# A change to a kernel

A Trainium2 kernel in Tile for eight cores. Each change is traced through the code before it is run; then its result is given, and at the end why.

## The inputs

From the reference program:

~~~python
D_MODEL = 1024
BATCH = 1
SEQ = 512
DEPTH = 1
CHUNK = 64
HEAD_DIM = 64
SWA_Q_HEADS = 8
SWA_KV_HEADS = 2
SWA_WINDOW = 128
WINDOW_CHUNKS = SWA_WINDOW // CHUNK
SWA_BLOCK = 128
FOX_HEADS = 4
SB_HEADS = 4
ATTN_BLOCK = 128
MIX_HEADS = SWA_Q_HEADS + FOX_HEADS + SB_HEADS
MIX_WIDTH = MIX_HEADS * HEAD_DIM
A_Q = SWA_Q_HEADS * HEAD_DIM
A_KV = SWA_KV_HEADS * HEAD_DIM
B_W = FOX_HEADS * HEAD_DIM
C_W = SB_HEADS * HEAD_DIM
IN_SPLITS = (A_Q, A_KV, A_KV, B_W, B_W, B_W, FOX_HEADS, C_W, C_W, C_W)
IN_WIDTH = A_Q + 2 * A_KV + 3 * B_W + FOX_HEADS + 3 * C_W
N_EXPERTS = 32
TOP_K = 4
D_EXPERT = D_MODEL
SWIGLU_LIMIT = 7.0
SWIGLU_ALPHA = 1.702
EXPERT_BLOCK = 256
EPS = 1e-5
kernel_name = "hybrid_chunk_causal_swa_fox_stickbreak_moe"
_drawn_inputs = setup_float32
def setup_float32(seed: int = 0) -> dict:
    key = jax.random.key(0)
    ks = jax.random.split(key, 20)
    nrm = lambda k, shape, s: jax.random.normal(k, shape, jnp.float32) * s
    d = D_MODEL
    return {
        "x": nrm(ks[0], (BATCH, SEQ, d), 1.0),
        "c": nrm(ks[1], (BATCH, d), 1.0),
        "norm1_gain": 1.0 + nrm(ks[2], (DEPTH, d), 0.05),
        "norm2_gain": 1.0 + nrm(ks[3], (DEPTH, d), 0.05),
        "ada_w": nrm(ks[4], (DEPTH, d, 6 * d), 0.5 * d ** -0.5),
        "ada_b": nrm(ks[5], (DEPTH, 6 * d), 0.02),
        "w_in": nrm(ks[6], (DEPTH, d, IN_WIDTH), d ** -0.5),
        "attn_sinks": nrm(ks[7], (DEPTH, SWA_Q_HEADS), 1.0),
        "forget_bias": 1.0 + nrm(ks[8], (DEPTH, FOX_HEADS), 0.5),
        "mix_out_gain": 1.0 + nrm(ks[9], (DEPTH, MIX_WIDTH), 0.05),
        "w_out": nrm(ks[10], (DEPTH, MIX_WIDTH, d), MIX_WIDTH ** -0.5),
        "router_w": nrm(ks[11], (DEPTH, d, N_EXPERTS), d ** -0.5),
        "router_b": nrm(ks[12], (DEPTH, N_EXPERTS), 0.01),
        "expert_w_gate_up": nrm(ks[13], (DEPTH, N_EXPERTS, d, 2 * D_EXPERT), d ** -0.5),
        "expert_b_gate_up": nrm(ks[14], (DEPTH, N_EXPERTS, 2 * D_EXPERT), 0.02),
        "expert_w_down": nrm(ks[15], (DEPTH, N_EXPERTS, D_EXPERT, d), D_EXPERT ** -0.5),
        "expert_b_down": nrm(ks[16], (DEPTH, N_EXPERTS, d), 0.02),
        "final_gain": 1.0 + nrm(ks[17], (d,), 0.05),
    }
def setup_float32(seed=0):
    import zlib
    import numpy as np
    out = dict(_drawn_inputs(seed))
    spreads = {}
    factors = {'attn_sinks': 64.0,
     'mix_out_gain': 2.738,
     'router_b': 12.698,
     'expert_b_gate_up': 8.0,
     'expert_b_down': 21.518}
    for name, (base, spread) in spreads.items():
        noise = np.random.default_rng([zlib.crc32(name.encode()), seed]).standard_normal(out[name].shape)
        drawn = base * np.exp(spread * noise) if base else spread * noise
        out[name] = __import__('jax').numpy.asarray(drawn.astype(out[name].dtype))
    for name, factor in factors.items():
        out[name] = (out[name] * factor).astype(out[name].dtype)
    return out
def setup_inputs():
    return {k: jnp.asarray(v).astype(jnp.bfloat16) for k, v in setup_float32(0).items()}
~~~

## The kernel

This version passes the check below. Parts that the changes do not touch are left out, as marked.

~~~python
import concourse.bass as bass
import concourse.tile as tile
from concourse import mybir
BF = mybir.dt.bfloat16
F32 = mybir.dt.float32
I32 = mybir.dt.int32
ALU = mybir.AluOpType
ACT = mybir.ActivationFunctionType
AXX = mybir.AxisListType.X
AXES = ("core_a", "core_b", "hbm")
GROUPS = [list(range(8))]
EPS = 1e-5
NEG = -1.0e30
C0 = 96
C1 = 128
NE = 32
HW = 1056
def input_shard_spec():
    return {
        "ada_w": (None, None, AXES),
        "ada_b": (None, AXES),
    }
def kernel(tc, ins, outs):
    nc = tc.nc
    out = outs[0]
    V, S, P, T = nc.vector, nc.scalar, nc.gpsimd, nc.tensor
    ds = bass.ds
    def bc(ap, shape):
        return ap.broadcast_to(shape)
    def mid(ap, n):
        return ap.unsqueeze(1).broadcast_to([ap.shape[0], n, ap.shape[1]])
    def last(ap, n):
        return ap.unsqueeze(2).broadcast_to([ap.shape[0], ap.shape[1], n])
    from contextlib import ExitStack
    with ExitStack() as es:
        con = es.enter_context(tc.sbuf_pool(name="con", bufs=1))
        wt = es.enter_context(tc.sbuf_pool(name="wt", bufs=7))
# ... lines 38 to 43 left out
        def ps(shape, dt=F32, tag="ps"):
            cnt[0] += 1
            return pools["p"].tile(shape, dt, name=f"ps{cnt[0]}", tag=tag)
        def ct(shape, dt, name):
            return con.tile(shape, dt, name=name)
        ET = mybir.EngineType
        ALL = {ET.PE, ET.DVE, ET.Activation, ET.Pool, ET.SP}
        NOSYNC = mybir.DependencyInfo(mybir.DependencyClass.NoSync, mybir.DependencyReason.DATA)
        SYNC = mybir.DependencyInfo(mybir.DependencyClass.Sync, mybir.DependencyReason.DATA)
# ... lines 53 to 55 left out
        def bulk(out_, in_, depth=None):
            i = nc.sync.dma_start(out=out_, in_=in_)
            depth = depth or flight[0]
            if len(hist) >= depth:
                tc.add_manual_dep(i.ins, hist[-depth], SYNC, reason="few loads in flight")
            if gate[0] is not None:
                tc.add_manual_dep(i.ins, gate[0], SYNC, reason="behind the exchange")
                gate[0] = None
            hist.append(i.ins.name)
        S.preload_act_table_set("natural_log_exp_and_others")
        att = ExitStack()
        at = att.enter_context(tc.sbuf_pool(name="at", bufs=1))
        aw = att.enter_context(tc.sbuf_pool(name="aw", bufs=2))
        pools["p"] = att.enter_context(tc.psum_pool(name="ppa", bufs=1))
        LO, HI = slice(0, 64), slice(64, 128)
        def a_(shape, dt, name, tag=None):
            return at.tile(shape, dt, name=name, tag=tag or name)
        def rsqrt(dst, src, scale):
            S.activation(out=dst, in_=src, func=ACT.Ln, scale=scale, bias=epst[0:src.shape[0], :])
            S.activation(out=dst, in_=dst, func=ACT.Exp, scale=-0.5)
        man = tc.manual_schedule(engines=ALL)
# ... lines 77 to 92 left out
        ada = wt.tile([128, 8, 768], BF, name="ada", tag="u")
# ... lines 94 to 96 left out
        win = wt.tile([128, 8, 580], BF, name="win", tag="u")
        wv = ins["w_in"][0].rearrange("(k p) n -> p k n", p=128)
        def win_load(dst, src):
            bulk(win[:, :, dst:dst + 64], wv[:, :, ds(src, 64)])
        nc.sync.dma_start(out=win[:, :, 448:452], in_=wv[:, :, 1536:1540], allow_slow_non_contiguous=True)
# ... lines 102 to 115 left out
        idb = ct([128, 128], BF, "idb")
        V.tensor_copy(idb[:], idf[:])
        io = ct([128, 128], F32, "io")
        P.iota(io[:], pattern=[[1, 128]], base=0, channel_multiplier=0, allow_small_or_imprecise_dtypes=True)
        k512 = aw.tile([128, 2, 512], F32, name="k512", tag="k512", bufs=1)
        P.iota(k512[:], pattern=[[-256, 2], [1, 512]], base=0, channel_multiplier=0, allow_small_or_imprecise_dtypes=True)
        di = aw.tile([128, 128], F32, name="di", tag="f2")
# ... lines 123 to 141 left out
        KB = a_([128, 576], BF, "KB")
# ... lines 143 to 148 left out
        S.activation(out=ce_[:], in_=ccol[:], func=ACT.Exp, scale=-1.0)
        V.tensor_scalar(out=ce_[:], in0=ce_[:], scalar1=1.0, scalar2=None, op0=ALU.add)
        V.reciprocal(ce_[:], ce_[:])
        ca = ct([128, 8], BF, "ca")
        V.tensor_mul(out=ca[:], in0=ce_[:], in1=ccol[:])
# ... lines 154 to 164 left out
        def mod_half(q):
            for j in range(6):
                for k in range(4):
                    T.matmul(pm[q][:, j:j + 1], lhsT=ada[:, 4 * q + k, 128 * j:128 * j + 128], rhs=ca[:, 4 * q + k:4 * q + k + 1], start=(k == 0), stop=(k == 3))
        def xn_T(b):
            for k in range(8):
                T.transpose(xnT[k // 2][:, k % 2, 128 * b:128 * b + 128], xn[:, b, 128 * k:128 * k + 128], idb[:])
# ... lines 172 to 179 left out
        V.tensor_add(out=mods[:], in0=pm[1][:, 0:6], in1=mods[:])
# ... lines 181 to 183 left out
        V.tensor_add(out=modr[:], in0=pmt[:], in1=adab[:])
        modall = ct([48, 128], F32, "modall")
        with tc.collective(replica_groups=GROUPS, shared_outs=[modall[:]], sems=1) as cc:
            inc = cc.remote_dma_broadcast_einops(modall[:], modr[:], remote_sem=cc.sems[0], repeat="R j p -> S (R j) p")
            cc.wait_inc(cc.sems[0], inc, acquire=[modall[:]])
        xs = a_([128, 8, 512], BF, "xs", "xh")
        for q in range(4):
# ... lines 191 to 198 left out
        V.tensor_scalar(out=half32[:], in0=io[:, ds(half, 1)], scalar1=32.0, scalar2=None, op0=ALU.mult)
        slope = ct([128, 1], F32, "slope")
        V.tensor_copy(slope[:], slt[:, ds(pid, 1)])
        S.activation(out=di[:], in_=di[:], func=ACT.Abs)
        wbias = a_([128, 4, 128], BF, "wbias")
        V.tensor_scalar(out=wbias[:], in0=mid(di[:], 4), scalar1=slope[:], scalar2=None, op0=ALU.mult)
        V.memset(wbias[0:64, 0, 64:128], NEG)
        V.tensor_add(out=qi[:], in0=qi[:], in1=half32[:])
        fmask = a_([128, 2, 512], BF, "fmask")
        V.tensor_scalar(out=fmask[:], in0=k512[:], scalar1=qi[:], scalar2=NEG, op0=ALU.is_gt, op1=ALU.mult)
        smi = aw.tile([128, 4, 8, 32], F32, name="smi", tag="k512", bufs=1)
# ... lines 210 to 219 left out
        V.scalar_tensor_tensor(out=a1[:], in0=mc[:, 8:16], scalar=1.0, in1=ncol[:, 0:8], op0=ALU.add, op1=ALU.mult)
# ... lines 221 to 228 left out
        V.scalar_tensor_tensor(out=a2[:], in0=mc[:, 32:40], scalar=1.0, in1=ncol[:, 8:16], op0=ALU.add, op1=ALU.mult)
        smask = a_([128, 4, 256], BF, "smask")
        V.tensor_scalar(out=smask[:], in0=smi[:].rearrange("p b s i -> p b (s i)"), scalar1=half32[:], scalar2=NEG, op0=ALU.is_ge, op1=ALU.mult)
# ... lines 232 to 235 left out
        wout = wt.tile([128, 8, 1024], BF, name="wout", tag="u")
# ... lines 237 to 240 left out
        def load_gu(e, nm, q):
            gv = ins["expert_w_gate_up"][0, ds(e, 1), :, :].rearrange("o (k p) n -> p (o k) n", p=128)
            w = wt.tile([128, 4, 2048], BF, name=f"wg{nm}{q}", tag="u")
            for k in range(4):
                bulk(w[:, k, :], gv[:, 4 * q + k, :])
            return w
        def load_dn(e, nm, gate_at=None):
            wd = wt.tile([128, 8, 1024], BF, name=f"wd{nm}", tag="u")
            dv = ins["expert_w_down"][0, ds(e, 1), :, :].rearrange("o (k p) n -> p (o k) n", p=128)
            for k in range(0, 8, 2):
                if gate_at and gate_at[0] == k:
                    gate[0] = gate_at[1]
                bulk(wd[:, k:k + 2, :], dv[:, k:k + 2, :])
            return wd
        def load_expert(e, nm):
            return [load_gu(e, nm, q) for q in range(2)], load_dn(e, nm)
        mgr = ct([16, 64], BF, "mgr")
# ... lines 258 to 292 left out
        def proj(p_, c0):
            for k in range(8):
                T.matmul(p_[:], lhsT=win[:, k, c0:c0 + 128], rhs=hT[:, k, :], start=(k == 0), stop=(k == 7))
# ... lines 296 to 302 left out
        S.activation(out=fya[:], in_=fy[:], func=ACT.Abs)
        S.activation(out=fya[:], in_=fya[:], func=ACT.Exp, scale=-1.0)
        S.activation(out=fya[:], in_=fya[:], func=ACT.Ln, bias=1.0)
        lf = ct([128, 4], F32, "lf")
        V.scalar_tensor_tensor(out=lf[:], in0=fy[:], scalar=0.0, in1=fya[:], op0=ALU.min, op1=ALU.subtract)
        lfh = ct([128, 4, 2], BF, "lfh")
        V.tensor_copy(lfh[:, :, 0], lf[:])
        V.tensor_sub(out=lfh[:, :, 1], in0=lf[:], in1=lfh[:, :, 0])
# ... lines 311 to 316 left out
        QS = a_([64, 256], BF, "QS")
        V.tensor_scalar(out=QS[:].rearrange("p (s i) -> p s i", i=32), in0=pC[0:64, :].rearrange(hv, h=2, i=32)[:, :, ds(half, 1), :].rearrange("p s o i -> p s (o i)"), scalar1=0.125, scalar2=None, op0=ALU.mult)
        KS = a_([64, 512], BF, "KS")
# ... lines 320 to 323 left out
        for hb in (1, 0):
# ... lines 325 to 330 left out
            az = aw.tile([128, 2, n], F32, name=f"az{hb}", tag=f"az{hb}", bufs=1)
# ... lines 332 to 339 left out
        QF = a_([128, 256], BF, "QF")
        V.tensor_scalar(out=QF[64:128, :].rearrange("p (s i) -> p s i", i=32), in0=pA[64:128, :].rearrange(hv, h=2, i=32)[:, :, ds(half, 1), :].rearrange("p s o i -> p s (o i)"), scalar1=0.125, scalar2=None, op0=ALU.mult)
        QA = a_([64, 512], BF, "QA")
# ... lines 343 to 353 left out
        V.tensor_reduce(out=wm[:], in_=pw[:], axis=AXX, op=ALU.max)
        V.tensor_scalar(out=wm[:], in0=wm[:], scalar1=snk[:], scalar2=-1.0, op0=ALU.max, op1=ALU.mult)
        wpr = aw.tile([128, 4, 128], F32, name="wpr", tag="f2")
# ... lines 357 to 360 left out
        S.activation(out=wsn[:], in_=wm[:], func=ACT.Exp, bias=snk[:])
# ... lines 362 to 387 left out
        def head_norm(dst, po, r, n, nm, bank):
            osq = aw.tile([128, 512], BF, name=f"osq{nm}", tag="b1", bufs=8)
            S.activation(out=osq[r, 0:n], in_=po, func=ACT.Square)
            pn = ps([128, 512], F32, bank)
            T.matmul(pn[r, 0:n], lhsT=onesb[r, 0:64], rhs=osq[r, 0:n], start=True, stop=True)
            ors = aw.tile([128, 512], F32, name=f"ors{nm}", tag="f2")
            S.activation(out=ors[r, 0:n], in_=pn[r, 0:n], func=ACT.Ln, scale=1.0 / 64, bias=epst[r, :])
            S.activation(out=ors[r, 0:n], in_=ors[r, 0:n], func=ACT.Exp, scale=-0.5)
            return V.tensor_mul(out=dst, in0=po, in1=ors[r, 0:n])
        poS = ps([128, 256], F32, "B6")
        for b in range(4):
            T.matmul(poS[HI, q0[b // 2]:256], lhsT=vv[:, b, 128:192], rhs=aT[b // 2][:, b % 2, :], start=(b == 0), stop=(b == 3), skip_group_check=True)
        fn = []
        for i in range(2):
            n = 256 * (i + 1)
            fm = aw.tile([128, 1], F32, name=f"fm{i}", tag="fm")
            V.tensor_reduce(out=fm[:], in_=pf[i][:, 0:n], axis=AXX, op=ALU.max, negate=True)
            fs = aw.tile([128, 1], F32, name=f"fs{i}", tag="fs")
            fp = aw.tile([128, 512], BF, name=f"fp{i}", tag="b1", bufs=8)
            S.activation(out=fp[:, 0:n], in_=pf[i][:, 0:n], func=ACT.Exp, bias=fm[:], accum_out=fs[:])
            V.reciprocal(fs[:], fs[:])
            f_ = aw.tile([128, 512], BF, name=f"fn{i}", tag="b1", bufs=8)
            V.tensor_scalar(out=f_[:, 0:n], in0=fp[:, 0:n], scalar1=fs[:], scalar2=None, op0=ALU.mult)
            fn.append(f_)
        V.tensor_add(out=wsum[:], in0=wsum[:], in1=wsn[:])
        V.reciprocal(wsum[:], wsum[:])
        wpn = aw.tile([128, 4, 128], BF, name="wpn", tag="b1", bufs=8)
        V.tensor_mul(out=wpn[:], in0=wpr[:], in1=last(wsum[:], 128))
        pwt = ps([128, 4, 128], BF, "B3")
        for j in range(4):
            T.transpose(pwt[:, j, :], wpn[:, j, :], idb[:])
        wpT = aw.tile([128, 4, 128], BF, name="wpT", tag="b1", bufs=8)
        V.tensor_copy(wpT[:], pwt[:])
# ... lines 421 to 425 left out
        for i in range(2):
            nb = 2 * (i + 1)
            pft = ps([128, 4, 128], BF, f"B{2 + 2 * i}")
            for b in range(nb):
                T.transpose(pft[:, b, :], fn[i][:, 128 * b:128 * b + 128], idb[:])
            ft = aw.tile([128, 4, 128], BF, name=f"ft{i}", tag="b1", bufs=8)
            V.tensor_copy(ft[:, 0:nb, :], pft[:, 0:nb, :])
# ... lines 433 to 441 left out
        rco = a_([128, 8, 64], BF, "rco")
        with tc.collective(replica_groups=GROUPS, shared_outs=[rco[:]], sems=1) as cc:
            inc = cc.remote_dma_broadcast_einops(rco[:], pay[:], remote_sem=cc.sems[0], rearrange="R p S f -> S p R f")
            cc.wait_inc(cc.sems[0], inc, acquire=[rco[:]])
        plc = ps([64, 32], F32, "B4")
        for k in range(8):
            T.matmul(plc[:], lhsT=mc[:, 24 + k:25 + k].broadcast_to([128, 64]), rhs=rwf[:, k, :], start=(k == 0), stop=(k == 7))
        lgc = a_([64, 32], F32, "lgc")
        V.tensor_add(out=lgc[:], in0=plc[:], in1=rbb[:])
        man = tc.manual_schedule(engines=ALL - {ET.SP})
        man.__enter__()
        hall = ct([128, 4, HW], BF, "hall")
        ccx = tc.collective(replica_groups=GROUPS, shared_outs=[hall[:]], sems=1)
        cc = ccx.__enter__()
        on = a_([128, 8, 64], BF, "on")
        V.tensor_mul(out=on[LO, :, :], in0=rco[LO, :, :], in1=last(mg[LO, 0:8], 64))
        for a in range(2):
            (V if a else P).tensor_mul(out=on[HI, 4 * a:4 * a + 4, :].rearrange("p t (h i) -> p (t h) i", h=2), in0=rco[HI, :, 32 * a:32 * a + 32], in1=last(mg[HI, 8 * a:8 * a + 8], 32))
        x2T = ct([128, 8, 64], F32, "x2T")
        x2a = a_([128, 8, 64], F32, "x2a")
# ... lines 462 to 467 left out
        for d in range(8):
            po = pop[d // 4][:, d % 4, :]
            for k in range(8):
                T.matmul(po, lhsT=wout[:, k, 128 * d:128 * d + 128], rhs=on[:, k, :], start=(k == 0), stop=(k == 7))
        for q in range(2):
            r = slice(4 * q, 4 * q + 4)
            V.tensor_mul(out=x2T[:, r, :], in0=pop[q][:], in1=last(mc[:, 16 + 4 * q:20 + 4 * q], 64))
            V.tensor_add(out=x2T[:, r, :], in0=x2T[:, r, :], in1=xT[:, r, :])
            S.activation(out=sq[:, r, :], in_=x2T[:, r, :], func=ACT.Square)
            V.tensor_mul(out=x2a[:, r, :], in0=x2T[:, r, :], in1=last(a2[:, r], 64))
            S.copy(x2b[:, r, :], x2a[:, r, :])
            for d in range(4 * q, 4 * q + 4):
                T.matmul(prs[:], lhsT=sq[:, d, :], rhs=onesb[:, 0:1], start=(d == 0), stop=(d == 7))
            for d in range(4 * q, 4 * q + 4):
                T.matmul(plg[:], lhsT=x2a[:, d, :], rhs=rwf[:, d, :], start=(d == 0), stop=(d == 7))
            for d in range(4):
                T.transpose(ph2[q][:, d, :], x2b[:, 4 * q + d, :], idb[:])
        rs2 = ct([64, 1], F32, "rs2")
        rsqrt(rs2[:], prs[:], 1.0 / 1024)
        lg = ct([64, 32], F32, "lg")
        V.scalar_tensor_tensor(out=lg[:], in0=plg[:], scalar=rs2[:], in1=lgc[:], op0=ALU.mult, op1=ALU.add)
        m8 = ct([64, 8], F32, "m8")
        V.max(out=m8[:], in_=lg[:])
        nm = ct([64, 1], F32, "nm")
        V.tensor_scalar(out=nm[:], in0=m8[:, 0:1], scalar1=-1.0, scalar2=None, op0=ALU.mult)
        ge = ct([64, 32], F32, "ge")
        last_exp = S.activation(out=ge[:], in_=lg[:], func=ACT.Exp, bias=nm[:])
        hp = a_([64, HW], BF, "hp")
        phf = [p_[:].rearrange("p a b -> p (a b)") for p_ in ph2]
        S.mul(hp[:, 512:1024], phf[1], rs2[:])
        V.tensor_scalar(out=hp[:, 0:512], in0=phf[0], scalar1=rs2[:], scalar2=None, op0=ALU.mult)
        gm = ct([64, 32], F32, "gm")
        gs = ct([64, 1], F32, "gs")
        V.scalar_tensor_tensor(out=gm[:], in0=lg[:], scalar=m8[:, 3:4], in1=ge[:], op0=ALU.is_ge, op1=ALU.mult, accum_out=gs[:])
        V.reciprocal(gs[:], gs[:])
        gf = ct([64, 32], BF, "gf")
        V.tensor_scalar(out=gf[:], in0=gm[:], scalar1=gs[:], scalar2=None, op0=ALU.mult)
        last_hp = V.tensor_copy(hp[:, 1024:1056], gf[:])
        inc = cc.remote_dma_broadcast_einops(hall[:], hp[:], remote_sem=cc.sems[0], repeat="R (b p) f -> S (R p) b f", sizes={"b": 4, "p": 16})
        cc.wait_inc(cc.sems[0], inc, acquire=[hall[:]])
        ccx.__exit__(None, None, None)
        pre_sig = S.preload_act_table_set("sigmoid_and_others")
        tc.add_manual_dep(pre_sig.ins, last_exp.ins.name, NOSYNC, reason="table order")
        man.__exit__(None, None, None)
        gate[0] = last_hp.ins.name
        wg1.append(load_gu(pid * 4 + 1, "1", 1))
        weights.append((wg1, load_dn(pid * 4 + 1, "1")))
        att.close()
        big = es.enter_context(tc.sbuf_pool(name="big", bufs=1, reuse_waits="tile"))
        wk = es.enter_context(tc.sbuf_pool(name="wk", bufs=2, reuse_waits="tile"))
        pools["p"] = es.enter_context(tc.psum_pool(name="ppm", bufs=8, reuse_waits="tile"))
        weights += [load_expert(pid * 4 + i, f"{i}") for i in (2, 3)]
        man = tc.manual_schedule(engines={ET.DVE, ET.PE, ET.Activation})
        man.__enter__()
        g2b = big.tile([128, 1024], F32, name="g2b")
        for dh in range(2):
            pg2 = ps([128, 512])
            for k in range(4):
                g = 40 + 4 * dh + k
                T.matmul(pg2[:, 128 * k:128 * k + 128], lhsT=idf[0:48, g:g + 1].broadcast_to([48, 128]), rhs=modall[:], start=True, stop=True)
            S.copy(g2b[:, 512 * dh:512 * dh + 512], pg2[:])
        def bias_cols(rows, nr, nm):
            pb = ps([128, 2, nr], BF)
            rv = rows[0:nr, :].rearrange("p (m two) -> p two m", two=2)
            for t in range(2):
                T.transpose(pb[:, t, :], rv[:, t, :], idb[0:nr, 0:nr])
            b = big.tile([128, 2, nr], F32, name=nm)
            V.tensor_copy(b[:, 0, :], pb[:, 0, :])
            V.tensor_scalar(out=b[:, 1, :], in0=pb[:, 1, :], scalar1=1.0, scalar2=None, op0=ALU.add)
            return b
        bcol = bias_cols(brow, 32, "bcol")
        pgt = ps([32, 64], BF)
        T.transpose(pgt[:], gf[:], idb[0:64, 0:64])
        gT = big.tile([32, 64], BF, name="gT")
        V.tensor_copy(gT[:], pgt[:])
        base = big.tile([128, 512], F32, name="base")
        pbd = ps([128, 512])
        for dh in range(2):
            T.matmul(pbd[64 * dh:64 * dh + 64, :], lhsT=gT[:], rhs=bdn[:, 512 * dh:512 * dh + 512], start=True, stop=True)
        for dh in range(2):
            r = slice(64 * dh, 64 * dh + 64)
            V.tensor_mul(out=base[r, :], in0=pbd[r, :], in1=g2b[r, 512 * dh:512 * dh + 512])
        px2 = ps([128, 512])
        for dh in range(2):
            for k in range(4):
                T.transpose(px2[64 * dh:64 * dh + 64, 128 * k:128 * k + 128], x2T[:, 4 * dh + k, :], idf[:])
        x2 = wk.tile([128, 512], F32, name="x2", tag="g_")
        S.copy(x2[:], px2[:])
        V.tensor_add(out=base[:], in0=base[:], in1=x2[:])
        pair = big.tile([128, 128], F32, name="pair")
# ... lines 558 to 561 left out
        for i in range(5):
            T.matmul(pwu2[:], lhsT=idb[:], rhs=wg0[0][:, 0, 0:512], start=True, stop=True)
        G = hall[:, :, 1024:1056]
        mk = big.tile([128, 4, 32], BF, name="mk")
        V.tensor_scalar(out=mk[:], in0=G, scalar1=0.0, scalar2=None, op0=ALU.is_gt)
        ppos = ps([128, 5, 32])
        for b in range(4):
            for b2 in range(b):
                T.matmul(ppos[:, b, :], lhsT=onesb[:], rhs=mk[:, b2, :], start=(b2 == 0), stop=False)
            T.matmul(ppos[:, b, :], lhsT=triU[:], rhs=mk[:, b, :], start=(b == 0), stop=True)
        for b2 in range(4):
            T.matmul(ppos[:, 4, :], lhsT=onesb[:], rhs=mk[:, b2, :], start=(b2 == 0), stop=(b2 == 3))
        t1 = big.tile([128, 4, 32], F32, name="t1")
        V.tensor_scalar(out=t1[:], in0=mk[:], scalar1=-1.0, scalar2=1.0e5, op0=ALU.add, op1=ALU.mult)
        pos = big.tile([128, 4, 32], F32, name="pos")
        V.tensor_add(out=pos[:], in0=ppos[:, 0:4, :], in1=t1[:])
        posl = big.tile([128, 4, 4], F32, name="posl")
        V.tensor_copy(posl[:], pos[:, :, ds(pid * 4, 4)])
        gl = big.tile([128, 4, 4], F32, name="gl")
        V.tensor_copy(gl[:], hall[:, :, ds(pid * 4 + 1024, 4)])
        def build_slots(n, pcol, nm):
            Ss = wk.tile([128, 4, n], BF, name=f"S{nm}", tag="Ss")
            for b in range(4):
                V.tensor_scalar(out=Ss[:, b, :], in0=io[:, 0:n], scalar1=pcol(b), scalar2=None, op0=ALU.is_equal)
            return Ss
        def gated(Sg, Ss, gcol):
            for b in range(4):
                P.tensor_scalar(out=Sg[:, b, :], in0=Ss[:, b, :], scalar1=gcol(b), scalar2=None, op0=ALU.mult)
        def back(Sg, nm):
            pt = ps([128, 4, 128], BF)
            for b in range(4):
                T.transpose(pt[:, b, :], Sg[:, b, :], idb[:])
            ST = big.tile([128, 512], BF, name=f"ST{nm}")
            S.copy(ST[:].rearrange("n (r b p) -> n b r p", r=8, b=4), pt[:].rearrange("n b (r p) -> n b r p", r=8))
            return ST
        def gather_mm(Ss, n, nm):
            Xg = wk.tile([128, 8, C1], BF, name=f"Xg{nm}", tag="Xg")
            pgs = []
            for k2 in range(2):
                pg = ps([128, 4, 128])
                pgs.append(pg)
                for kk in range(4):
                    k = 4 * k2 + kk
                    for b in range(4):
                        T.matmul(pg[:, kk, 0:n], lhsT=hall[:, b, 128 * k:128 * k + 128], rhs=Ss[:, b, :], start=(b == 0), stop=(b == 3))
            return Xg, pgs
        def gather_out(Xg, pgs, n):
            for k2 in range(2):
                V.tensor_add(out=Xg[:, 4 * k2:4 * k2 + 4, 0:n], in0=pgs[k2][:, :, 0:n], in1=last(mc[:, 24 + 4 * k2:28 + 4 * k2], n))
        sigs = [None]
        def hidden_mm(Xg, wg, q, n):
            wgv = [g[:].rearrange("p k (m two) -> p k two m", two=2) for g in wg]
            pgl = [ps([128, 4, 128]) for _ in range(2)]
            for t in range(2):
                for jj in range(4):
                    j = 4 * q + jj
                    for k in range(8):
                        T.matmul(pgl[t][:, jj, 0:n], lhsT=wgv[k // 4][:, k % 4, t, 128 * j:128 * j + 128], rhs=Xg[:, k, 0:n], start=(k == 0), stop=(k == 7))
            return pgl
        def hidden_out(act, pgl, bcol, bo, q, n, nm):
            gl_ = wk.tile([128, 4, C1], F32, name=f"g{nm}{q}", tag="g_")
            ll_ = wk.tile([128, 4, C1], F32, name=f"l{nm}{q}", tag="l_")
            for jj in range(4):
                j = bo + 4 * q + jj
                V.tensor_scalar(out=gl_[:, jj, 0:n], in0=pgl[0][:, jj, 0:n], scalar1=bcol[:, 0, j:j + 1], scalar2=7.0, op0=ALU.add, op1=ALU.min)
            sg = wk.tile([128, 4, C1], F32, name=f"s{nm}{q}", tag="s_", bufs=1)
            sigs[0] = S.activation(out=sg[:, :, 0:n], in_=gl_[:, :, 0:n], func=ACT.Sigmoid, scale=1.702)
            for jj in range(4):
                j = bo + 4 * q + jj
                V.tensor_scalar(out=ll_[:, jj, 0:n], in0=pgl[1][:, jj, 0:n], scalar1=bcol[:, 1, j:j + 1], scalar2=8.0, op0=ALU.add, op1=ALU.min)
            V.scalar_tensor_tensor(out=ll_[:, :, 0:n], in0=ll_[:, :, 0:n], scalar=-6.0, in1=gl_[:, :, 0:n], op0=ALU.max, op1=ALU.mult)
            V.tensor_mul(out=act[:, 4 * q:4 * q + 4, 0:n], in0=ll_[:, :, 0:n], in1=sg[:, :, 0:n])
        def new_act(nm):
            return wk.tile([128, 8, C1], BF, name=f"act{nm}", tag="act")
        def down(act, wd, n, nm):
            Y = big.tile([n, 1024], BF, name=f"Y{nm}")
            py = [ps([n, 512]) for _ in range(2)]
            for j in range(8):
                for dh in range(2):
                    T.matmul(py[dh][:], lhsT=act[:, j, 0:n], rhs=wd[:, j, 512 * dh:512 * dh + 512], start=(j == 0), stop=(j == 7))
            for dh in range(2):
                V.tensor_mul(out=Y[:, 512 * dh:512 * dh + 512], in0=py[dh][:], in1=g2b[0:n, 512 * dh:512 * dh + 512])
            return Y
        YT = big.tile([128, 8, 4 * C0], BF, name="YT")
        Sgs = big.tile([128, 4, 4 * C0], BF, name="Sgs")
        def down_mm(act, wd, py, js):
            for j in js:
                for m in range(8):
                    T.matmul(py[m // 4][:, m % 4, :], lhsT=wd[:, j, 128 * m:128 * m + 128], rhs=act[:, j, 0:C0], start=(j == 0 and m % 4 == 0), stop=(j == 7), skip_group_check=True)
        def down_out(py, i):
            for q in range(2):
                V.tensor_mul(out=YT[:, 4 * q:4 * q + 4, C0 * i:C0 * i + C0], in0=py[q][:], in1=last(mc[:, 40 + 4 * q:44 + 4 * q], C0))
        def chunk(u):
            r = slice(128 * u, 128 * u + 128)
            pY = ps([128, 8, 128], BF)
            for m in range(8):
                T.transpose(pY[:, m, :], YT[:, m, r], idb[:])
            Y = big.tile([128, 1024], BF, name=f"Yc{u}")
            S.copy(Y[:], pY[:].rearrange("p a b -> p (a b)"))
            return Y, back(Sgs[:, :, r], f"c{u}")
        def slots(i):
            Ss = build_slots(C0, lambda b: posl[:, b, i:i + 1], f"{i}")
            gated(Sgs[:, :, C0 * i:C0 * i + C0], Ss, lambda b: gl[:, b, i:i + 1])
            return Ss
        S_cur = slots(0)
        X_cur, pg_cur = gather_mm(S_cur, C0, "0")
        gather_out(X_cur, pg_cur, C0)
        S_cur = slots(1)
        nx = big.tile([128, 32], F32, name="nx")
        cn = big.tile([128, 32], F32, name="cn")
        V.tensor_copy(cn[:], ppos[:, 4, :])
        V.tensor_scalar(out=nx[:], in0=cn[:], scalar1=float(C0), scalar2=None, op0=ALU.is_gt)
        for i in range(1, 4):
            V.scalar_tensor_tensor(out=nx[:], in0=cn[:], scalar=float(C0 + i * C1), in1=nx[:], op0=ALU.is_gt, op1=ALU.add)
        cum = [big.tile([128, 32], F32, name=f"cum{i}") for i in range(2)]
        src = nx
        for i, st in enumerate((1, 2, 4, 8, 16)):
            dst = cum[i % 2]
            V.tensor_copy(dst[:, 0:st], src[:, 0:st])
            V.tensor_add(out=dst[:, st:32], in0=src[:, st:32], in1=src[:, 0:32 - st])
            src = dst
        ci = src
        ce = big.tile([128, 32], F32, name="cexc")
        V.tensor_sub(out=ce[:], in0=ci[:], in1=nx[:])
        def extra_select(r):
            idx = wk.tile([128, 1], F32, name=f"xi{r}", tag="xi")
            V.tensor_scalar(out=idx[:], in0=pidf[:], scalar1=8.0 * r, scalar2=None, op0=ALU.add)
            sl = wk.tile([128, 32], F32, name=f"xs{r}", tag="xs")
            V.tensor_scalar(out=sl[:], in0=ci[:], scalar1=idx[:], scalar2=None, op0=ALU.is_gt)
            V.scalar_tensor_tensor(out=sl[:], in0=ce[:], scalar=idx[:], in1=sl[:], op0=ALU.is_le, op1=ALU.mult)
            tmp = wk.tile([128, 32], F32, name=f"xt{r}", tag="xt")
            ex = wk.tile([128, 1], F32, name=f"xe{r}", tag="xe")
            V.scalar_tensor_tensor(out=tmp[:], in0=sl[:], scalar=1.0, in1=io[:, 0:32], op0=ALU.mult, op1=ALU.mult, accum_out=ex[:])
            exi = wk.tile([128, 1], I32, name=f"xei{r}", tag="xei")
            V.tensor_copy(exi[:], ex[:])
            cx = wk.tile([128, 1], F32, name=f"xc{r}", tag="xc")
            V.scalar_tensor_tensor(out=tmp[:], in0=sl[:], scalar=1.0, in1=ce[:], op0=ALU.mult, op1=ALU.mult, accum_out=cx[:])
            bs = wk.tile([128, 1], F32, name=f"xb{r}", tag="xb")
            V.tensor_sub(out=bs[:], in0=idx[:], in1=cx[:])
            V.tensor_scalar(out=bs[:], in0=bs[:], scalar1=float(C1), scalar2=float(C0), op0=ALU.mult, op1=ALU.add)
            t4 = wk.tile([128, 4, 32], F32, name=f"x4{r}", tag="x4")
            V.tensor_mul(out=t4[:], in0=pos[:], in1=mid(sl[:], 4))
            px = wk.tile([128, 4], F32, name=f"xp{r}", tag="xp")
            V.tensor_reduce(out=px[:], in_=t4[:], axis=AXX, op=ALU.add)
            V.tensor_scalar(out=px[:], in0=px[:], scalar1=bs[:], scalar2=None, op0=ALU.subtract)
            t5 = wk.tile([128, 4, 32], F32, name=f"x5{r}", tag="x4")
            V.tensor_mul(out=t5[:], in0=G, in1=mid(sl[:], 4))
            gx = wk.tile([128, 4], F32, name=f"xg{r}", tag="xg")
            V.tensor_reduce(out=gx[:], in_=t5[:], axis=AXX, op=ALU.add)
            return exi, px, gx
        def extra_weights(exi, r):
            ev = nc.sync.value_load(exi[0:1, 0:1], min_val=0, max_val=31)
            br = wk.tile([8, 256], BF, name=f"xbr{r}", tag="xbr")
            nc.sync.dma_start(out=br[:], in_=ins["expert_b_gate_up"][0, ds(ev, 1), :].rearrange("e (j m) -> (e j) m", m=256))
            return load_expert(ev, f"x{r}"), br
        def extra_slots(px, gx, r):
            Ss = build_slots(C1, lambda b: px[:, b:b + 1], f"x{r}")
            Sg = wk.tile([128, 4, C1], BF, name=f"Sgx{r}", tag="Sg", bufs=1)
            gated(Sg, Ss, lambda b: gx[:, b:b + 1])
            return Ss, Sg
        def extra_ffn(w, br, Xg, r):
            bx = bias_cols(br, 8, f"bx{r}")
            act = new_act(f"x{r}")
            for q in range(2):
                hidden_out(act, hidden_mm(Xg, w[0], q, C1), bx, 0, q, C1, f"x{r}")
            return down(act, w[1], C1, f"x{r}")
        tiles = []
        for i in range(4):
            wg, wd = weights[i]
            act = new_act(f"{i}")
            hidden_out(act, hidden_mm(X_cur, wg, 0, C0), bcol, 8 * i, 0, C0, f"{i}")
            if i >= 2:
                tiles.append(chunk(i - 2))
            if i == 0:
                exi, px, gx = extra_select(0)
            elif i < 3:
                S_cur = slots(i + 1)
            else:
                S_cur, Sgx = extra_slots(px, gx, 0)
            pq = hidden_mm(X_cur, wg, 1, C0)
            py = [ps([128, 4, C0]) for _ in range(2)]
            down_mm(act, wd, py, range(4))
            hidden_out(act, pq, bcol, 8 * i, 1, C0, f"{i}")
            n = C0 if i < 3 else C1
            X_cur, pg = gather_mm(S_cur, n, f"{i + 1}")
            gather_out(X_cur, pg, n)
            down_mm(act, wd, py, range(4, 8))
            down_out(py, i)
            if i == 2:
                wx, brx = extra_weights(exi, 0)
        def scatter(po, s, tl, first=True, end=True, cols=slice(0, 512)):
            for i, (Y, ST) in enumerate(tl):
                for dh in range(2):
                    T.matmul(po[64 * dh:64 * dh + 64, :], lhsT=ST[:, 64 * s:64 * s + 64], rhs=Y[:, 512 * dh + cols.start:512 * dh + cols.stop], start=(first and i == 0), stop=(end and i == len(tl) - 1), skip_group_check=True)
        part0 = big.tile([128, 8, 512], BF, name="part0")
        po = [ps([128, 512]) for _ in range(4)]
        for s in range(4):
            scatter(po[s], s, tiles[0:2], end=False)
        tiles.append(chunk(2))
        STx = back(Sgx, "x0")
        for s in range(8):
            if s < 4:
                scatter(po[s], s, tiles[2:3], first=False)
                p_ = po[s]
            else:
                p_ = ps([128, 512])
                scatter(p_, s, tiles)
            if s % 2:
                V.tensor_copy(part0[:, s, :], p_[:])
            else:
                S.copy(part0[:, s, :], p_[:])
        rcv = [wt.tile([128, 8, 256], BF, name=f"rcv{c}", tag="u") for c in range(2)]
        ccx = tc.collective(replica_groups=GROUPS, shared_outs=[r_[:] for r_ in rcv], sems=2)
        cc = ccx.__enter__()
        xt = (extra_ffn(wx, brx, X_cur, 0), STx)
        part = [big.tile([128, 8, 256], BF, name=f"part{c + 1}") for c in range(2)]
        incs = []
        for c in range(2):
            cs = slice(256 * c, 256 * c + 256)
            for s2 in range(4):
                po = ps([128, 2, 256])
                for u in range(2):
                    s = 2 * s2 + u
                    if u:
                        T.matmul(po[:, u, :], lhsT=idb[:], rhs=part0[:, s, cs], start=True, stop=False, skip_group_check=True)
                    scatter(po[:, u, :], s, [xt], first=(u == 0), cols=cs)
                S.copy(part[c][:, 2 * s2 + 1, :], po[:, 1, :])
                V.tensor_add(out=part[c][:, 2 * s2, :], in0=po[:, 0, :], in1=part0[:, 2 * s2, cs])
            incs.append(cc.remote_dma_broadcast_einops(rcv[c][:], part[c][:], remote_sem=cc.sems[c], rearrange="R p S f -> S p R f"))
        pre_ln = S.preload_act_table_set("natural_log_exp_and_others")
        pr = ps([128, 512])
        T.matmul(pr[:], lhsT=idf[:], rhs=base[:], start=True, stop=False, skip_group_check=True)
        pwu = ps([128, 512])
        for i in range(5):
            T.matmul(pwu[:], lhsT=idb[:], rhs=part[1][:, 6:8, :].rearrange("p a f -> p (a f)"), start=True, stop=True)
        fsq = wk.tile([128, 512], F32, name="fsq", tag="l_")
        fss = big.tile([128, 2], F32, name="fss")
        prg = wk.tile([128, 512], F32, name="prg", tag="g_")
        pfs = ps([128, 1])
        for c in range(2):
            cs = slice(256 * c, 256 * c + 256)
            cc.wait_inc(cc.sems[c], incs[c], acquire=[rcv[c][:]])
            for r in range(8):
                T.matmul(pr[:, cs], lhsT=idb[:], rhs=rcv[c][:, r, :], start=False, stop=(r == 7), skip_group_check=True)
            S.activation(out=fsq[:, cs], in_=pr[:, cs], func=ACT.Square, accum_out=fss[:, c:c + 1])
            V.tensor_mul(out=prg[:, cs], in0=pr[:, cs], in1=fg2[:, cs])
        ccx.__exit__(None, None, None)
        for c in range(2):
            T.matmul(pfs[:], lhsT=pair[:], rhs=fss[:, c:c + 1], start=(c == 0), stop=(c == 1))
        frs = big.tile([128, 1], F32, name="frs")
        rsqrt(frs[:], pfs[:], 1.0 / 1024)
        yo = big.tile([128, 512], BF, name="yo")
        V.tensor_scalar(out=yo[:, 0:352], in0=prg[:, 0:352], scalar1=frs[:], scalar2=None, op0=ALU.mult)
        S.mul(yo[:, 352:512], prg[:, 352:512], frs[:])
        man.__exit__(None, None, None)
        fin = wt.tile([128, 8, 512], BF, name="fin", tag="u")
        with tc.collective(replica_groups=GROUPS, shared_outs=[fin[:]], sems=1) as cc:
            inc = cc.remote_dma_broadcast_einops(fin[:], yo[:], remote_sem=cc.sems[0], repeat="R p f -> S p R f")
            cc.wait_inc(cc.sems[0], inc, acquire=[fin[:]])
        ov = out[0].rearrange("(r q) (h f) -> q h r f", q=64, h=2)
        for h in range(2):
            nc.sync.dma_start(out=ov[:, h, :, :], in_=fin[64 * h:64 * h + 64, :, :])
~~~

## The check

Each version is built for the chip and then run in the instruction-level simulator with its race detector on. The run must end, and the outputs must be finite and agree with the reference within bounds. A version can fail by a data race, a semaphore race, a deadlock, NaN or inf, wrong values, a read of memory that it has not written, or a refusal by the build. The simulator fills memory that was never written with NaN and refuses most reads of bytes that still belong to an earlier tile. Tile gives a tile its slot at its first write; tiles of one tag take their slots in the order in which the code first writes them, while other ready work may be reordered; a deadlock over slots is found when the kernel is built.

## Change 1, to the kernel above

~~~diff
--- before.py
+++ after.py
@@ -579,19 +579,18 @@
         V.tensor_copy(posl[:], pos[:, :, ds(pid * 4, 4)])
         gl = big.tile([128, 4, 4], F32, name="gl")
         V.tensor_copy(gl[:], hall[:, :, ds(pid * 4 + 1024, 4)])
-        def build_slots(n, pcol, nm):
+        def build_slots(n, pcols, nm):
             Ss = wk.tile([128, 4, n], BF, name=f"S{nm}", tag="Ss")
-            for b in range(4):
-                V.tensor_scalar(out=Ss[:, b, :], in0=io[:, 0:n], scalar1=pcol(b), scalar2=None, op0=ALU.is_equal)
+            V.tensor_tensor(out=Ss[:], in0=mid(io[:, 0:n], 4), in1=last(pcols, n), op=ALU.is_equal)
             return Ss
         def gated(Sg, Ss, gcol):
             for b in range(4):
                 P.tensor_scalar(out=Sg[:, b, :], in0=Ss[:, b, :], scalar1=gcol(b), scalar2=None, op0=ALU.mult)
-        def back(Sg, nm):
+        def back(Sg, nm, tag=None):
             pt = ps([128, 4, 128], BF)
             for b in range(4):
                 T.transpose(pt[:, b, :], Sg[:, b, :], idb[:])
-            ST = big.tile([128, 512], BF, name=f"ST{nm}")
+            ST = big.tile([128, 512], BF, name=f"ST{nm}", tag=tag or f"ST{nm}")
             S.copy(ST[:].rearrange("n (r b p) -> n b r p", r=8, b=4), pt[:].rearrange("n b (r p) -> n b r p", r=8))
             return ST
         def gather_mm(Ss, n, nm):
@@ -626,21 +625,23 @@
                 V.tensor_scalar(out=gl_[:, jj, 0:n], in0=pgl[0][:, jj, 0:n], scalar1=bcol[:, 0, j:j + 1], scalar2=7.0, op0=ALU.add, op1=ALU.min)
             sg = wk.tile([128, 4, C1], F32, name=f"s{nm}{q}", tag="s_", bufs=1)
             sigs[0] = S.activation(out=sg[:, :, 0:n], in_=gl_[:, :, 0:n], func=ACT.Sigmoid, scale=1.702)
+            V.tensor_mul(out=gl_[:, :, 0:n], in0=gl_[:, :, 0:n], in1=sg[:, :, 0:n])
             for jj in range(4):
                 j = bo + 4 * q + jj
                 V.tensor_scalar(out=ll_[:, jj, 0:n], in0=pgl[1][:, jj, 0:n], scalar1=bcol[:, 1, j:j + 1], scalar2=8.0, op0=ALU.add, op1=ALU.min)
-            V.scalar_tensor_tensor(out=ll_[:, :, 0:n], in0=ll_[:, :, 0:n], scalar=-6.0, in1=gl_[:, :, 0:n], op0=ALU.max, op1=ALU.mult)
-            V.tensor_mul(out=act[:, 4 * q:4 * q + 4, 0:n], in0=ll_[:, :, 0:n], in1=sg[:, :, 0:n])
+            V.scalar_tensor_tensor(out=act[:, 4 * q:4 * q + 4, 0:n], in0=ll_[:, :, 0:n], scalar=-6.0, in1=gl_[:, :, 0:n], op0=ALU.max, op1=ALU.mult)
         def new_act(nm):
             return wk.tile([128, 8, C1], BF, name=f"act{nm}", tag="act")
         def down(act, wd, n, nm):
-            Y = big.tile([n, 1024], BF, name=f"Y{nm}")
+            Y = big.tile([n, 1024], BF, name=f"Y{nm}", tag="Yx")
             py = [ps([n, 512]) for _ in range(2)]
             for j in range(8):
                 for dh in range(2):
                     T.matmul(py[dh][:], lhsT=act[:, j, 0:n], rhs=wd[:, j, 512 * dh:512 * dh + 512], start=(j == 0), stop=(j == 7))
-            for dh in range(2):
-                V.tensor_mul(out=Y[:, 512 * dh:512 * dh + 512], in0=py[dh][:], in1=g2b[0:n, 512 * dh:512 * dh + 512])
+            for c in range(2):
+                for dh in range(2):
+                    f = slice(512 * dh + 256 * c, 512 * dh + 256 * c + 256)
+                    V.tensor_mul(out=Y[:, f], in0=py[dh][:, 256 * c:256 * c + 256], in1=g2b[0:n, f])
             return Y
         YT = big.tile([128, 8, 4 * C0], BF, name="YT")
         Sgs = big.tile([128, 4, 4 * C0], BF, name="Sgs")
@@ -651,38 +652,46 @@
         def down_out(py, i):
             for q in range(2):
                 V.tensor_mul(out=YT[:, 4 * q:4 * q + 4, C0 * i:C0 * i + C0], in0=py[q][:], in1=last(mc[:, 40 + 4 * q:44 + 4 * q], C0))
-        def chunk(u):
-            r = slice(128 * u, 128 * u + 128)
+        def chunk_Y(u, parts=1):
             pY = ps([128, 8, 128], BF)
             for m in range(8):
-                T.transpose(pY[:, m, :], YT[:, m, r], idb[:])
+                T.transpose(pY[:, m, :], YT[:, m, 128 * u:128 * u + 128], idb[:])
             Y = big.tile([128, 1024], BF, name=f"Yc{u}")
-            S.copy(Y[:], pY[:].rearrange("p a b -> p (a b)"))
-            return Y, back(Sgs[:, :, r], f"c{u}")
+            pv = pY[:].rearrange("p a b -> p (a b)")
+            if parts == 2:
+                V.tensor_copy(Y[:, 512:1024], pv[:, 512:1024])
+                S.copy(Y[:, 0:512], pv[:, 0:512])
+            else:
+                S.copy(Y[:], pv)
+            return Y
+        def chunk(u):
+            return chunk_Y(u), back(Sgs[:, :, 128 * u:128 * u + 128], f"c{u}")
         def slots(i):
-            Ss = build_slots(C0, lambda b: posl[:, b, i:i + 1], f"{i}")
+            Ss = build_slots(C0, posl[:, :, i], f"{i}")
             gated(Sgs[:, :, C0 * i:C0 * i + C0], Ss, lambda b: gl[:, b, i:i + 1])
             return Ss
         S_cur = slots(0)
         X_cur, pg_cur = gather_mm(S_cur, C0, "0")
         gather_out(X_cur, pg_cur, C0)
         S_cur = slots(1)
-        nx = big.tile([128, 32], F32, name="nx")
-        cn = big.tile([128, 32], F32, name="cn")
-        V.tensor_copy(cn[:], ppos[:, 4, :])
-        V.tensor_scalar(out=nx[:], in0=cn[:], scalar1=float(C0), scalar2=None, op0=ALU.is_gt)
-        for i in range(1, 4):
-            V.scalar_tensor_tensor(out=nx[:], in0=cn[:], scalar=float(C0 + i * C1), in1=nx[:], op0=ALU.is_gt, op1=ALU.add)
-        cum = [big.tile([128, 32], F32, name=f"cum{i}") for i in range(2)]
-        src = nx
-        for i, st in enumerate((1, 2, 4, 8, 16)):
-            dst = cum[i % 2]
-            V.tensor_copy(dst[:, 0:st], src[:, 0:st])
-            V.tensor_add(out=dst[:, st:32], in0=src[:, st:32], in1=src[:, 0:32 - st])
-            src = dst
-        ci = src
-        ce = big.tile([128, 32], F32, name="cexc")
-        V.tensor_sub(out=ce[:], in0=ci[:], in1=nx[:])
+        def extra_counts():
+            nx = big.tile([128, 32], F32, name="nx")
+            cn = big.tile([128, 32], F32, name="cn")
+            V.tensor_copy(cn[:], ppos[:, 4, :])
+            V.tensor_scalar(out=nx[:], in0=cn[:], scalar1=float(C0), scalar2=None, op0=ALU.is_gt)
+            for i in range(1, 4):
+                V.scalar_tensor_tensor(out=nx[:], in0=cn[:], scalar=float(C0 + i * C1), in1=nx[:], op0=ALU.is_gt, op1=ALU.add)
+            cum = [big.tile([128, 32], F32, name=f"cum{i}") for i in range(2)]
+            src = nx
+            for i, st in enumerate((1, 2, 4, 8, 16)):
+                dst = cum[i % 2]
+                V.tensor_copy(dst[:, 0:st], src[:, 0:st])
+                V.tensor_add(out=dst[:, st:32], in0=src[:, st:32], in1=src[:, 0:32 - st])
+                src = dst
+            ci = src
+            ce = big.tile([128, 32], F32, name="cexc")
+            V.tensor_sub(out=ce[:], in0=ci[:], in1=nx[:])
+            return ci, ce
         def extra_select(r):
             idx = wk.tile([128, 1], F32, name=f"xi{r}", tag="xi")
             V.tensor_scalar(out=idx[:], in0=pidf[:], scalar1=8.0 * r, scalar2=None, op0=ALU.add)
@@ -715,7 +724,7 @@
             nc.sync.dma_start(out=br[:], in_=ins["expert_b_gate_up"][0, ds(ev, 1), :].rearrange("e (j m) -> (e j) m", m=256))
             return load_expert(ev, f"x{r}"), br
         def extra_slots(px, gx, r):
-            Ss = build_slots(C1, lambda b: px[:, b:b + 1], f"x{r}")
+            Ss = build_slots(C1, px[:], f"x{r}")
             Sg = wk.tile([128, 4, C1], BF, name=f"Sgx{r}", tag="Sg", bufs=1)
             gated(Sg, Ss, lambda b: gx[:, b:b + 1])
             return Ss, Sg
@@ -732,11 +741,9 @@
             hidden_out(act, hidden_mm(X_cur, wg, 0, C0), bcol, 8 * i, 0, C0, f"{i}")
             if i >= 2:
                 tiles.append(chunk(i - 2))
-            if i == 0:
-                exi, px, gx = extra_select(0)
-            elif i < 3:
+            if 0 < i < 3:
                 S_cur = slots(i + 1)
-            else:
+            elif i == 3:
                 S_cur, Sgx = extra_slots(px, gx, 0)
             pq = hidden_mm(X_cur, wg, 1, C0)
             py = [ps([128, 4, C0]) for _ in range(2)]
@@ -745,6 +752,11 @@
             n = C0 if i < 3 else C1
             X_cur, pg = gather_mm(S_cur, n, f"{i + 1}")
             gather_out(X_cur, pg, n)
+            if i == 0:
+                ci, ce = extra_counts()
+                exi, px, gx = extra_select(0)
+                cti = big.tile([128, 1], I32, name="cti")
+                V.tensor_copy(cti[:], ci[:, 31:32])
             down_mm(act, wd, py, range(4, 8))
             down_out(py, i)
             if i == 2:
@@ -754,13 +766,16 @@
                 for dh in range(2):
                     T.matmul(po[64 * dh:64 * dh + 64, :], lhsT=ST[:, 64 * s:64 * s + 64], rhs=Y[:, 512 * dh + cols.start:512 * dh + cols.stop], start=(first and i == 0), stop=(end and i == len(tl) - 1), skip_group_check=True)
         part0 = big.tile([128, 8, 512], BF, name="part0")
-        po = [ps([128, 512]) for _ in range(4)]
-        for s in range(4):
+        STc2 = back(Sgs[:, :, 256:384], "c2")
+        STx = back(Sgx, "x0")
+        po = [ps([128, 512]) for _ in range(5)]
+        for s in range(2):
+            scatter(po[s], s, tiles, end=False)
+        tiles.append((chunk_Y(2, 2), STc2))
+        for s in range(2, 5):
             scatter(po[s], s, tiles[0:2], end=False)
-        tiles.append(chunk(2))
-        STx = back(Sgx, "x0")
         for s in range(8):
-            if s < 4:
+            if s < 5:
                 scatter(po[s], s, tiles[2:3], first=False)
                 p_ = po[s]
             else:
@@ -770,6 +785,25 @@
                 V.tensor_copy(part0[:, s, :], p_[:])
             else:
                 S.copy(part0[:, s, :], p_[:])
+        man.__exit__(None, None, None)
+        def more(r):
+            exi, px, gx = extra_select(r)
+            w, br = extra_weights(exi, r)
+            Ss, Sg = extra_slots(px, gx, r)
+            Xg, pg = gather_mm(Ss, C1, f"x{r}")
+            gather_out(Xg, pg, C1)
+            tl = [(extra_ffn(w, br, Xg, r), back(Sg, f"x{r}", "STm"))]
+            for s in range(8):
+                po = ps([128, 512])
+                scatter(po, s, tl)
+                V.tensor_add(out=part0[:, s, :], in0=po[:], in1=part0[:, s, :])
+        total = nc.values_load(cti[0:1, 0:1], min_val=0, max_val=24)
+        with tc.If(total > 8):
+            more(1)
+            with tc.If(total > 16):
+                more(2)
+        man = tc.manual_schedule(engines={ET.DVE, ET.PE, ET.Activation})
+        man.__enter__()
         rcv = [wt.tile([128, 8, 256], BF, name=f"rcv{c}", tag="u") for c in range(2)]
         ccx = tc.collective(replica_groups=GROUPS, shared_outs=[r_[:] for r_ in rcv], sems=2)
         cc = ccx.__enter__()
@@ -814,10 +848,10 @@
         V.tensor_scalar(out=yo[:, 0:352], in0=prg[:, 0:352], scalar1=frs[:], scalar2=None, op0=ALU.mult)
         S.mul(yo[:, 352:512], prg[:, 352:512], frs[:])
         man.__exit__(None, None, None)
-        fin = wt.tile([128, 8, 512], BF, name="fin", tag="u")
-        with tc.collective(replica_groups=GROUPS, shared_outs=[fin[:]], sems=1) as cc:
-            inc = cc.remote_dma_broadcast_einops(fin[:], yo[:], remote_sem=cc.sems[0], repeat="R p f -> S p R f")
-            cc.wait_inc(cc.sems[0], inc, acquire=[fin[:]])
+        fin = [wt.tile([64, 8, 512], BF, name=f"fin{h}", tag="u") for h in range(2)]
         ov = out[0].rearrange("(r q) (h f) -> q h r f", q=64, h=2)
-        for h in range(2):
-            nc.sync.dma_start(out=ov[:, h, :, :], in_=fin[64 * h:64 * h + 64, :, :])
+        with tc.collective(replica_groups=GROUPS, shared_outs=[f_[:] for f_ in fin], sems=2) as cc:
+            incs = [cc.remote_dma_broadcast_einops(fin[h][:], yo[64 * h:64 * h + 64, :], remote_sem=cc.sems[h], repeat="R p f -> S p R f") for h in range(2)]
+            for h in range(2):
+                cc.wait_inc(cc.sems[h], incs[h], acquire=[fin[h][:]])
+                nc.sync.dma_start(out=ov[:, h, :, :], in_=fin[h][:])
~~~

### Trace

1. The diff, in order.
- `build_slots`: four `tensor_scalar` become one `tensor_tensor` into tag `Ss`. `back` gets a tag argument.
- `hidden_out`: products regrouped; the last op writes `act`.
- `down`: tag `Yx`, multiplies in four parts.
- `chunk` split; `chunk_Y(u, 2)` evacuates one bank with V and S.
- `extra_counts` moves into trip i=0, right before `extra_select(0)`; `cti` is new.
- Tail: `STc2` and `STx` first, five `po` banks.
- Manual schedule closed; `tc.If` around `more(1)`, `more(2)`; reopened.
- `fin` becomes two [64, 8, 512] tiles with two semaphores and the stores inside the collective.

2. `build_slots` shapes: `mid(io[:, 0:n], 4)` is [128, 4, n]; `posl[:, :, i]` is [128, 4] and `last` widens it to [128, 4, n]. For i=0 n is 96, for extras `px[:]` with n=128. Both inputs are fp32 SBUF from partition 0, so the Trainium skill's warning on inputs in different quadrants does not apply. Each column b is compared with its own position, as in the old loop.

3. `hidden_out`: is `gl_` overwritten while S reads it? V's `tensor_mul(out=gl_, in0=gl_, in1=sg)` reads `sg`, which the sigmoid produces after reading `gl_`; the tracked dependency orders both. The result is max(ll, -6)·(gl·sg), the old product regrouped. `act` columns 4q..4q+3 are written for q=0 and 1 before `down_mm` reads j 0..3 and 4..7.

4. `extra_counts` now keeps `ppos` alive into trip 0. Can eight PSUM slots run out? After `ppos` come the two `pg` of gather 0, `pgl` (2), `pq` (2), `py` (2), then `pg` (2). Gather 0's banks are freed by `gather_out`, and the first `pgl` by `hidden_out` q=0, both earlier in V's order than anything PE then needs. At the second `pg`: `ppos` 1, `pq` 2, `py` 2, `pg` 2, seven of eight. A strict rotation would hand `ppos`'s slot to the eighth later tile, `py[1]`, whose release would sit behind `gather_out` on V: a cycle. Slots come from a pool of free ones, though, and gather 0's two are free by then; no cycle.

5. Names: `ci, ce = extra_counts()` runs before `extra_select(0)`; `exi` is read at i=2 and `px`, `gx` at i=3. At i=0 `S_cur` is still `slots(1)`, right for gather 1; trips 1 and 2 make slots 2 and 3; trip 3 makes the extra slots. `cti` is an int32 copy of `ci[:, 31:32]`, written before `values_load`.

6. Tail. `tiles` holds chunks 0 and 1 after trips 2 and 3. `back(Sgs[:, :, 256:384], "c2")` needs columns written by `slots(2)` and `slots(3)`, both gated before. po[0], po[1] get chunks 0 and 1 with start on i=0; chunk 2 is appended; po[2..4] get `tiles[0:2]`; then s=0..4 add `tiles[2:3]` with `first=False`, and s=5..7 run all three from start. Each `po` is a full bank (512 fp32), and the two dh halves lie in different quadrants, so no start clears another group. Slots: five `po` plus `pY` is six.

7. `chunk_Y(2, 2)`: `pY` is 8·128·2 = 2048 bytes, one bank, read by V and S. Would that collide? The skill counts even two reads of one bank and quadrant by two engines as a collision. Tile serializes any same-bank pair of two engines within a tensor, so one copy waits for the other. The two halves together fill Y.

8. `more(r)`: weight slots. Tag `u` has seven. `wx` holds three until `extra_ffn(wx, ...)` below the branches; `more(1)` takes three, six in all; the slots of weights 3 were last read by `down_mm` of trip 3. `more(2)` takes the free slot and then those of x1, released by its FFN. `rcv` needs two with `wx` three.

9. Small tags across the branches. `xbr` has two: `brx` is held, x1 takes the other and frees it in `bias_cols`, x2 follows. `Xg` has the same pattern with `X_cur`. `Sg` has one: `STx` now reads Sgx before the branch, and x1's `back` precedes x2's gating. `Yx` is one slot, used x1, x2, x0 in the order written, each read by its scatter before the next. `STm` is likewise one slot, separate from `STx0`. Growth in `big` is about 1 KiB plus small columns; a total cannot be formed from the printed lines.

10. `bulk` inside the branch adds dependencies on `hist` names. These point from an inner load to an earlier or enclosing one, never from outside into a skipped body, since no `bulk` follows the branches. `gate[0]` was consumed long before. The branch contains no collective, and `ci` comes from the gathered `hall`, so all cores agree on it.

11. Bound of `total`: 2048 assignments with more than 96 for one extra gives at most 21, inside `max_val=24`. Idx for r=2 spans 16 to 23, which covers it. When the branch is not taken `part0` is unchanged; when taken, V adds `po` in place before the final parts read it.

12. Final exchange: `yo[64h:64h+64]` is [64, 512], repeated into [64, 8, 512]; `ov[:, h]` is [64, 8, 512]. Semaphores are separate per half, so one half's arrivals cannot satisfy the other's wait. Each store reads `fin[h]` after `wait_inc(..., acquire=[fin[h][:]])`, the shape already used when PE reads `rcv[c]` inside its collective. A tile takes 8 KiB of a 16 KiB slot. `yo` is written by V and S over 0:352 and 352:512 before the sends.

13. Weighing: no fault was found. The riskiest new accesses are the instructions in the conditional body with tiles held across it, closed by the free slots counted in steps 8 and 9, and `ppos` held longer, closed by gather 0's release in `gather_out`. What remains is the builder's handling of the branch between two manual schedules, which no printed line contradicts. The forecast is that the version will pass.

Verdict before the run: it passes the check (chance of passing: 77 in 100).

### Result

The version deadlocked.

~~~text
concourse.bass_interp.DeadlockException: Deadlock detected!
Tile xbr1_2368 (needed by I-2334, BassTileConditionalBlock from kernel.py::801) is waiting for a slot of tag 'xbr' of pool 'wk' (bufs=2); only 1 of that tag's slots is held (by xbr0_1920), but this control-flow block can't start until as many are free as its body uses.
If the tiles on a line above must be live at the same time, raise bufs= for their tag or give some of them another tag.
Core 0, ins I-2986, InstRemoteDMABroadcastHostgenTriggerAnt from kernel.py::809 deadlocked waiting for instruction I-2705, InstDMACopy from kernel.py::57 to start in instruction I-2986
Core 0, ins I-2986, InstRemoteDMABroadcastHostgenTriggerAnt from kernel.py::809 deadlocked waiting for instruction I-2381, InstDMACopy from kernel.py::57 to start in instruction I-2986
Core 0, ins I-2989, InstMatmult from kernel.py::533 deadlocked waiting for instruction I-2655, InstMatmult from kernel.py::767 to start in instruction I-2989
Core 0, ins I-2989, InstMatmult from kernel.py::533 deadlocked waiting for instruction I-2979, InstMatmult from kernel.py::767 to start in instruction I-2989
Core 0, ins I-2990, InstMatmult from kernel.py::533 deadlocked waiting for instruction I-2989, InstMatmult from kernel.py::533 to start in instruction I-2990
Core 0, ins I-2992, InstTensorCopy from kernel.py::535 deadlocked waiting for instruction I-2989, InstMatmult from kernel.py::533 to complete in instruction I-2992
Core 0, ins I-2992, InstTensorCopy from kernel.py::535 deadlocked waiting for instruction I-2990, InstMatmult from kernel.py::533 to complete in instruction I-2992
Core 0, ins I-2992, InstTensorCopy from kernel.py::535 deadloc
~~~

## Trying a fix

The message says that the block from line 801, `with tc.If(total > 8):`, needs the slots its body uses before it can start. `xbr` has bufs=2. `more(1)` and the nested `more(2)` write `xbr1` and `xbr2`, while `xbr0` is `brx`, whose last reader is `extra_ffn(wx, brx, X_cur, 0)` below the block. One slot is free, two are demanded, and the reader is queued behind the block: I-2989 and I-2992 (lines 533 and 535, `bias_cols`) wait for `scatter` matmuls of line 767. The listing is cut. `X_cur` in `Xg` has the same pattern, and `wx` leaves four of seven `u` slots against six body tiles. The added branch above that FFN is the fault. Running the FFN first frees all three tags, where more `xbr` slots would cure one. Its `Y` then crosses the block, so it cannot share the single `Yx` slot.

~~~diff
--- before.py
+++ after.py
@@ -634,5 +634,5 @@
             return wk.tile([128, 8, C1], BF, name=f"act{nm}", tag="act")
         def down(act, wd, n, nm):
-            Y = big.tile([n, 1024], BF, name=f"Y{nm}", tag="Yx")
+            Y = big.tile([n, 1024], BF, name=f"Y{nm}", tag="Yx0" if nm == "x0" else "Yc0")
             py = [ps([n, 512]) for _ in range(2)]
             for j in range(8):
@@ -657,5 +657,5 @@
             for m in range(8):
                 T.transpose(pY[:, m, :], YT[:, m, 128 * u:128 * u + 128], idb[:])
-            Y = big.tile([128, 1024], BF, name=f"Yc{u}")
+            Y = big.tile([128, 1024], BF, name=f"Yc{u}", tag=f"Yc{u}")
             pv = pY[:].rearrange("p a b -> p (a b)")
             if parts == 2:
@@ -786,4 +786,5 @@
             else:
                 S.copy(part0[:, s, :], p_[:])
+        xt = (extra_ffn(wx, brx, X_cur, 0), STx)
         man.__exit__(None, None, None)
         def more(r):
@@ -808,5 +809,4 @@
         ccx = tc.collective(replica_groups=GROUPS, shared_outs=[r_[:] for r_ in rcv], sems=2)
         cc = ccx.__enter__()
-        xt = (extra_ffn(wx, brx, X_cur, 0), STx)
         part = [big.tile([128, 8, 256], BF, name=f"part{c + 1}") for c in range(2)]
         incs = []
~~~

Before the block `brx`, `X_cur` and `wx` have had their last readers, so `xbr` and `Xg` each have two free slots and `u` has seven for six tiles. `Yx0` keeps its own slot; the body's `Y` takes `Yc0`, whose chunk was scattered earlier, so `big` does not grow. No printed PSUM tile stays live. The remaining risk is a second fault behind the deadlock: the total space, the branch's registers, or the final stores inside the collective. A pass is more likely than not. Chance of passing: 72 in 100.

The patched version was refused by the build.

~~~text
(Matmult: I-936)Source Kernel "test_kernel:timed_kernel"File "kernel.py",line 553 [INTERNAL_ERROR] [NCC_IBIR151] PSUM partition on transpose matrix multiplication outputs must be 0, got partition 64 instead! - Please open a support ticket at https:/issues/new. You may also be able to obtain more information using the 'XLA_IR_DEBUG' and 'XLA_HLO_DEBUG' environment variables.
~~~

### A second try, on top of the first

The run shows that the first fault is gone: the schedule is found, no slot wait remains, and another refusal now shows. NCC_IBIR151 names I-936 at line 553, `T.transpose(px2[64 * dh:64 * dh + 64, ...], x2T[:, 4 * dh + k, :], idf[:])`. At `dh` = 1 its output starts at partition 64, and the message demands 0. The change does not touch this line, and the kernel before it passed; likely the branch alters how the build treats it, which no printed line proves. The repair must leave the same values in `px2` from partition 0. Column blocks k and 4 + k laid side by side form a 128 by 128 block whose transpose puts block 4 + k on rows 64 to 127. The other printed transposes whose outputs are declared in print start at partition 0.

~~~diff
--- before.py
+++ after.py
@@ -549,7 +549,9 @@
             V.tensor_mul(out=base[r, :], in0=pbd[r, :], in1=g2b[r, 512 * dh:512 * dh + 512])
         px2 = ps([128, 512])
+        x2c = wk.tile([128, 4, 128], F32, name="x2c", tag="l_")
         for dh in range(2):
-            for k in range(4):
-                T.transpose(px2[64 * dh:64 * dh + 64, 128 * k:128 * k + 128], x2T[:, 4 * dh + k, :], idf[:])
+            V.tensor_copy(x2c[:, :, 64 * dh:64 * dh + 64], x2T[:, 4 * dh:4 * dh + 4, :])
+        for k in range(4):
+            T.transpose(px2[:, 128 * k:128 * k + 128], x2c[:, k, :], idf[:])
         x2 = wk.tile([128, 512], F32, name="x2", tag="g_")
         S.copy(x2[:], px2[:])
~~~

`px2[64h+i, 128k+p]` still equals `x2T[p, 4h+k, i]`, now from four full transposes at partition 0. `x2c` is 2 KiB, the size of the `l_` slots, so `wk` does not grow, and its readers come before any FFN needs that slot back. The remaining risk is the same refusal at a transpose in a left-out line, or a further fault in the branch or the final stores that the build had hidden. Chance of passing: 66 in 100.

The patched version passed the check.

The run confirms that the patched version builds and passes, though it was not run on a chip. It cures the deadlock: the `x0` FFN ends before the branch. Given up is that FFN's place inside the open exchange. One sentence of the first try is inexact: in the first listing only I-2989 waits for matmuls of line 767, while I-2992 waits for I-2989 and I-2990, both of line 533. No run tested the demand on `u` and `Xg`, or the move to `Yc0`, alone. The `px2` hunk met the refusal, but "likely the branch alters how the build treats it" stays a guess: the first kernel passed with that line.

## Why change 1 failed

A control-flow block waits at its start for all the slots of a tag that the tiles made in its body use, nested blocks included; the message states the wait. A tile whose reader comes after the block must leave those slots free. Before the change no block stood there. The second message gives another rule, here for the float32 transposes of line 553: their PSUM output starts at partition 0. Why it was not applied to the first kernel's same line is not shown.

On a chip. The build stops while the instructions are being ordered, so no program exists and nothing reaches a chip.

The trace in hindsight. Step 9 looked at the right tag and went wrong: "x1 takes the other and frees it in `bias_cols`, x2 follows." It assumed that slots are handed out one by one inside the branch. It said the same of `Xg`, and step 8 made the same assumption for tag `u`: "the free slot and then those of x1". No run confirms that `u` or `Xg` would have blocked as well.

The evidence was printed: `more(2)` stood in an `If` nested in the first, `wk` has `bufs=2`, and `extra_ffn(wx, brx, X_cur, 0)` comes below. Tile also schedules all that an `If` block holds as one unit, which should have prompted a count of the slots that the whole body uses against the free ones.

Step 13 named tiles held across the conditional body as the riskiest access, then closed it with that count. The transpose that the second message refused stood unchanged in a kernel that had passed, so the diff gave the trace no reason to look at it.

To carry over. When a `tc.If` is added around code that makes tiles, count per tag the slots that the tiles made in the whole body use, nested `If`s included, against the slots left free by tiles whose last reader comes after the block.
